# A change to a kernel

A Trainium2 kernel in raw Bass. Each change is traced through the code before it is run; then its result is given, and at the end why.

## The inputs

From the reference program:

~~~python
D_MODEL = 1024
BATCH = 1
SEQ = 512
DEPTH = 2
GRID_W = 64
CTX_LEN = 256
N_MIXERS = 4
Q_BLOCK = 128
ROPE_THETA = 10000.0
NORM_EPS = 1e-6
CONV_WIDTH = 31
CONV_PAD = CONV_WIDTH // 2
GQA_HEADS = 16
GQA_KV_HEADS = 4
GQA_GROUP = GQA_HEADS // GQA_KV_HEADS
GQA_HEAD_DIM = D_MODEL // GQA_HEADS
POOL_WINDOWS = (2, 4, 8, 16)
POOL_GROUP = D_MODEL // len(POOL_WINDOWS)
MLA_HEADS = 16
MLA_NOPE = 64
MLA_ROPE = 32
MLA_V = 64
MLA_QK = MLA_NOPE + MLA_ROPE
MLA_Q_LORA = 768
MLA_KV_LORA = 256
D_FF = 4 * D_MODEL
N_CONV = (DEPTH + 3) // N_MIXERS
N_GQA = (DEPTH + 2) // N_MIXERS
N_POOL = (DEPTH + 1) // N_MIXERS
N_MLA = DEPTH // N_MIXERS
DEPTH_2 = 1
EPS = 1e-6
CHUNK = 128
GM_GROUPS = 8
GM_GROUP_DIM = 64
GM_WIDTH = GM_GROUPS * GM_GROUP_DIM
WINDOW = 128
Q_HEADS = 8
KV_HEADS = 2
Q_PER_KV = Q_HEADS // KV_HEADS
HEAD_DIM = 64
ATTN_WIDTH = Q_HEADS * HEAD_DIM
KV_WIDTH = KV_HEADS * HEAD_DIM
REL_BUCKETS = 32
REL_MAX_EXACT = REL_BUCKETS // 2
REL_MAX_DIST = 128
TOP_K = 2
def setup_inputs(seed=0):
    out = dict(first_inputs(seed))
    for name, value in second_inputs(seed + 1).items():
        if name != "x":
            out[name + "_2"] = value
    return out
def setup_inputs(seed=0):
    import zlib
    import numpy as np
    out = dict(_drawn_inputs(seed))
    spreads = {}
    factors = {'ctx': 2.958,
     'norm1_g': 3.973,
     'conv_b_dw': 4.95,
     'conv_ln_g': 2.813,
     'conv_ln_b': 4.475,
     'gqa_q_norm': 8.0,
     'gqa_k_norm': 8.0,
     'attn_norm_g_2': 3.785,
     'gm_v_norm_g_2': 6.774,
     'gm_b_spatial_2': 4.823,
     'attn_sinks_2': 45.508,
     'ffn_norm_g_2': 3.121,
     'router_group_b_2': 4.605,
     'router_expert_b_2': 21.621}
    for name, (base, spread) in spreads.items():
        noise = np.random.default_rng([zlib.crc32(name.encode()), seed]).standard_normal(out[name].shape)
        drawn = base * np.exp(spread * noise) if base else spread * noise
        out[name] = __import__('jax').numpy.asarray(drawn.astype(out[name].dtype))
    for name, factor in factors.items():
        out[name] = (out[name] * factor).astype(out[name].dtype)
    return out
~~~

## The kernel

This version passes the check below. Parts that the changes do not touch are left out, as marked.

~~~python
from contextlib import ExitStack, contextmanager
import numpy as np
import concourse.bass as bass
from concourse import mybir
F32 = mybir.dt.float32
F32R = mybir.dt.float32r
I32 = mybir.dt.int32
U32 = mybir.dt.uint32
ALU = mybir.AluOpType
ACT = mybir.ActivationFunctionType
AX = mybir.AxisListType
P = 128
D = 1024
KT = D // P
CTX, LAT = 256, 512
# ... lines 16 to 23 left out
N_EXP, E_FF = 16, 512
SLOTS_MAX = N_EXP + (2 * LAT - N_EXP) // P
LIST = SLOTS_MAX + 1
QK_UNITS = 12
AL_OF_POOL = (2, 5)
Y_OF_POOL = (1, 3, 5, 7)
NORMS = 6
# ... lines 31 to 36 stand in the diff
PE_TAPS = (0, 6, 6, 6, 6, 6, 6, 9)
CHUNKS_OF_TILE = ((5, 6, 7), (8, 9), (10, 11), (12, 13), (14, 15), (16,), (17,), (18, 19, 20, 21, 22, 23))
(M_ID, M_MEAN, M_ROT, M_DUP0, M_DUP1, M_TRI, M_ONE, M_FLIP) = range(8)
N_MATS = 8
def shape_constants():
# ... lines 42 to 44 left out
    m[M_MEAN] = 1.0 / D
# ... lines 46 to 64 left out
    half = BUCKETS // 2
# ... lines 66 to 85 left out
    ramp = np.zeros((P, 64), np.float32)
# ... lines 87 to 92 left out
class Program:
    def __init__(self, eng, chain=None, counts="cgqu"):
        self.eng, self.chain, self.counts = eng, chain, counts
        self.n = {"c": 0, "g": 0, "q": 0, "u": 0}
        self.r = {"c": 0, "g": 0, "q": 0, "u": 0}
    def at(self, key, more=0):
        return self.n[key] + more + self.r[key]
    def step(self, ins):
        ins.then_inc(self.chain, 1)
        self.n["c"] += 1
        self.eng.wait_ge(self.chain, self.at("c"))
# ... lines 104 to 106 left out
    def loop(self, count, start=0, **per):
        assert per.get("g", 0) % RING == 0
        per = {k: v for k, v in per.items() if k in self.counts}
        n0, r0 = dict(self.n), dict(self.r)
# ... lines 111 to 122 left out
def _build(nc, ctx, A, out):
    place = [16512]
    def region(nbytes):
        at = place[0]
# ... lines 127 to 129 left out
    def sb(name, shape, dt=F32, at=None):
        size = int(np.prod(shape[1:])) * 4
        size += -size % 32
        return nc.alloc_sbuf_tensor_at(name, shape, dt, offset=region(size) if at is None else at)
# ... lines 134 to 137 left out
    S = Sems()
    x = sb("x", [P, KT, TOK])
    ah_at = region(KT * TOK * 4)
# ... lines 141 to 143 left out
    h_at = region(4 * 4 * TOK * 4)
# ... lines 145 to 156 left out
    e_at = region(20480)
# ... lines 158 to 211 left out
    st2 = sb("st2", [P, 2, 32], at=e_at + 18432)
    sinks = sb("sinks", [P, 8], at=e_at + 18688)
    gst = sb("gst", [P, 16], at=e_at + 18720)
# ... lines 215 to 217 left out
    one_hot = sb("one_hot", [BUCKETS + 1, 3 * P], at=u_at + 12320)
    rel_line = sb("rel_line", [8, 3 * P], at=u_at + 13856)
    bs_rows = sb("bs_rows", [8, P], at=u_at + 15392)
# ... lines 221 to 236 stand in the diff
    rb = sb("rb", [P, 20], at=h_at + 35456)
    ramp = sb("ramp", [P, 64], at=h_at + 35552)
    ids = sb("ids", [P, 4], I32, h_at + 35808)
    lg = sb("lg", [P, 4, 20], at=h_at + 35840)
    rt = sb("rt", [P, 24, 64], at=h_at + 36160)
    pos_i = sb("pos_i", [P, 8], U32, h_at + 42304)
    idx_all = sb("idx_all", [P, LIST], I32, h_at + 42336)
    idx1 = sb("idx1", [P, 1], U32, h_at + 42464)
    meta = sb("meta", [P, 32], I32, h_at + 42496)
# ... lines 246 to 252 left out
    acc = [pb("acc0"), pb("acc1")]
    pa, pbk = pb("pa"), pb("pb")
# ... lines 255 to 257 left out
    yo_d = nc.dram_tensor("expert_rows_dram", [LIST * P, D], F32, kind="Internal").ap()
# ... lines 259 to 261 left out
    def token_cols(bank, c0=0):
# ... lines 263 to 303 left out
    def feed_forward(e, up, down, up_steps=0, beside=None):
        def at(place):
            if beside and place in beside:
                beside[place]()
# ... lines 308 to 314 left out
        with e.loop(3, g=16, q=16, u=24, c=8 * up_steps) as i:
# ... lines 316 to 336 left out
    def load_slot(e, src, k):
        r = e.n["g"] % RING
        e.eng.wait_ge(S["lo_ready"], e.at("q", 1 - RING))
        e.eng.dma_start(raw[r][:, :].rearrange("p (k n) -> p k n", k=k),
                        src.rearrange("(k p) n -> p k n", p=P)).then_inc(S[f"raw_in{r}"], 16)
    def split_high(e):
# ... lines 343 to 345 left out
        e.eng.activation(whi[e.n["q"] % 2][:, :], raw[r][:, :], ACT.Copy).then_inc(S["hi_ready"], 1)
# ... lines 347 to 350 left out
    def split_low(e):
        b = e.n["q"] % 2
        e.eng.wait_ge(S["hi_ready"], e.at("q", 1))
        e.eng.tensor_tensor(wlo[b][:, :], raw[e.n["g"] % RING][:, :], whi[b][:, :].bitcast(F32),
                            ALU.subtract).then_inc(S["lo_ready"], 1)
    def run_group(e, group, first=None, last=None, operand=None, per_tile=1):
        keys = [g[0] for g in group]
        ins = None
# ... lines 359 to 392 left out
        bank = acc[e.n["u"] % 2]
# ... lines 394 to 425 left out
    def free_unit(e, ins, then_read=False):
# ... lines 427 to 436 left out
    def norm_act(e, n, k, segs, k_root, split=True, early=None, affine=None):
        c0 = segs[0][0]
        total = square_sum[n == NORMS - 1]
        for i in range(KT):
            e.eng.wait_ge(S["acc_free"], e.at("u", 2 if n == 0 else 3 - KT + i))
# ... lines 442 to 450 left out
        for i in range(KT):
# ... lines 452 to 460 left out
            e.eng.activation(ah[:, i, c0:TOK], y[:, i, c0:TOK], ACT.Copy).then_inc(S["ah_ready"], 1)
            if k and i == KT - 3:
                early()
    def y_tile(e, i, segs, n, scale, shift):
        for s0, s1, v in segs:
            src, gain, bias = scaled[i % 3][:, s0:s1], msc[:, scale, i:i + 1, v], mod[:, i + shift:i + shift + 1, v]
# ... lines 467 to 471 left out
    def add_squares(e, n, segs):
        c0 = segs[0][0]
        total = square_sum[n == NORMS - 1][:, c0:TOK]
        for i in range(1, KT - 1):
# ... lines 476 to 478 left out
            e.eng.tensor_tensor(total, total, squares[(i - 1) % 2][:, c0:TOK], ALU.add).then_inc(S["sq_added"], 1)
    def spread_mean(e, n, segs, k_root):
        blocks = range(segs[0][0] // P, TOK // P)
        total, last = square_sum[n == NORMS - 1], squares[(KT - 2) % 2]
# ... lines 483 to 499 left out
    def low_tile(e, k, segs, i):
        c0 = segs[0][0]
# ... lines 502 to 528 left out
    def norm_dve(e, stats, segs, k_spread, operand=None, affine=None, gain=None):
        c0 = segs[0][0]
# ... lines 531 to 540 left out
        def by_root(i):
            e.eng.tensor_tensor(scaled[i % 3][:, c0:TOK], x[:, i, c0:TOK], token_cols(pa, c0), ALU.mult
# ... lines 543 to 545 left out
        for i in range(KT):
            if i in AL_OF_POOL:
                e.eng.wait_ge(S["ah_ready"], KT * operand + i + 1)
            else:
# ... lines 550 to 555 stand in the diff
    @block.sync
    def _(sp):
        e = Program(sp, counts="gq")
        sp.dma_start(xin[:, 0:NB_C, :], A["ctx"][0].rearrange("(b p) d -> p b d", p=P)).then_inc(S["x_in"], 16)
        sp.dma_start(xin[:, NB_C:, :], A["x"][0].rearrange("(b p) d -> p b d", p=P)).then_inc(S["x_in"], 16)
        pw1, pw2 = A["conv_w_pw1"][0], A["conv_w_pw2"][0]
        def load_pw(q):
            r = q % RING
            if q >= RING:
                sp.wait_ge(S["lo_ready"], q + 1 - RING)
            if q < 2 * KT:
                at = q // 2 * P + q % 2 * D
                src = pw1[:, at:at + P]
            else:
                src = pw2[:, (q - 2 * KT) * P:(q - 2 * KT) * P + P]
            sp.dma_start(raw[r][:, :].rearrange("p (k n) -> p k n", k=KT),
                         src.rearrange("(k p) n -> p k n", p=P)).then_inc(S[f"raw_in{r}"], 16)
# ... lines 573 to 588 left out
        def load_ff(layer, beside=None):
            up = A["w_ff1"][layer]
            down = A["w_ff2"][layer]
# ... lines 592 to 600 left out
        def prepare_loads():
            operand_done(e, 5)
            sp.wait_ge(S["mask_row"], 1)
            for dst, src in ((rel[0:BUCKETS, :], A["rel_bias_2"]), (one_hot[:, :], A["one_hot"]),
                             (ws_in[:, :, :], A["gm_w_spatial_2"][0].rearrange("g t s -> t g s")),
                             (bs_rows[:, :], A["gm_b_spatial_2"][0]), (group[:, :], A["group"])):
                sp.dma_start(dst, src).then_inc(S["prep_in"], 16)
        def prepare_line():
            sp.wait_ge(S["line_ready"], 1)
            sp.dma_start(rel_t.ap(), rel_line[:, :]).then_inc(S["line_out"], 16)
            sp.wait_ge(S["line_out"], 16)
            sp.dma_start(bias_rev[:, :, :], bass.AP(rel_t, 0, [[1, P], [3 * P, 8], [1, 2 * P]])).then_inc(S["rev_in"], 16)
        load_ff(1, {"after the first chunk": prepare_loads, "after the last up": prepare_line})
        sp.dma_start(gvn[:, :], A["gm_v_norm_g_2"].to_broadcast([P, LAT])).then_inc(S["gains_in"], 16)
        sp.dma_start(sinks[:, :], A["attn_sinks_2"].to_broadcast([P, 8])).then_inc(S["gains_in"], 16)
        w_in = A["w_in_2"][0]
        slots(e, 4, lambda i: load_slot(e, w_in[:, i * P:i * P + P], KT))
        slots(e, 4, lambda i: load_slot(e, w_in[256 * i:256 * i + 256, 512:1024], 2))
        slots(e, 22, lambda i: load_slot(e, w_in[:, bass.ds(i * P + 1024, P)], KT))
        with e.loop(2, g=4, q=4) as i:
            for s in range(2):
                for w in ("w_proj_a_2", "w_proj_b_2"):
                    load_slot(e, A[w][0][:, bass.ds(i * 512 + s * 256, 256)], 4)
# ... lines 624 to 629 stand in the diff
            sp.dma_start(rw[:, :, 4 + 4 * g:8 + 4 * g],
                         A["router_expert_w_2"][0, g].rearrange("(k p) n -> p k n", p=P)).then_inc(S["route_in"], 16)
        sp.dma_start(rb[:, 0:4], A["router_group_b_2"].to_broadcast([P, 4])).then_inc(S["route_in"], 16)
        sp.dma_start(rb[:, 4:20], A["router_expert_b_2"].rearrange("l g e -> l (g e)").to_broadcast([P, 16])
                     ).then_inc(S["route_in"], 16)
        sp.dma_start(ramp[:, :], A["ramp"]).then_inc(S["route_in"], 16)
        sp.dma_start(ids[:, :], A["ids"]).then_inc(S["route_in"], 16)
        sp.dma_start(fgain[:, :], A["final_norm_g_2"].rearrange("(a d) -> a d", a=1).to_broadcast([P, D])
# ... lines 638 to 657 stand in the diff
        sp.wait_ge(S["stored"], 16 * NB_L)
    @block.scalar
    def _(act):
# ... lines 661 to 663 left out
        act.dma_start(mats[:, :, :], A["mats"].rearrange("n p q -> p n q")).then_inc(S["mats_in"], 16)
        act.dma_start(vec_rows[0:96, 0, :], A["b_mod"].rearrange("l (m p) -> (l m) p", p=P)).then_inc(S["consts_in"], 16)
        row = 0
        for name, count in vectors:
            src = A[name].rearrange("(c p) -> c p", p=P) if name == "c_ctx" else \
                A[name].rearrange("l (c p) -> (l c) p", p=P)
            act.dma_start(vec_rows[row:row + 8 * count, 1, :], src).then_inc(S["consts_in"], 16)
# ... lines 671 to 674 left out
        act.dma_start(rope[:, :, :], A["rope"].rearrange("n p t -> p n t")).then_inc(S["consts_in"], 16)
        for n, name in enumerate(("gqa_q_norm", "gqa_k_norm")):
            for h in range(2):
                act.dma_start(qk_gain[HD * h:HD * h + HD, n:n + 1],
                              A[name].rearrange("l (d o) -> (l d) o", o=1)).then_inc(S["consts_in"], 16)
# ... lines 680 to 684 left out
        def copy_row(n, bank):
            act.wait_ge(S["mod_used"], n * 4 + 4)
            act.activation(mod_row[n % 2][:, :], bank, ACT.Copy).then_inc(S["mod_copied"], 1)
# ... lines 688 to 696 left out
        def take_taps(i):
# ... lines 698 to 702 left out
            act.activation(taps[i % 2][:, TAPS:TAPS + 1], cols[:, bias:bias + 1], ACT.Copy).then_inc(S["taps_ready"], 1)
# ... lines 704 to 712 left out
        for i in range(KT):
            act.wait_ge(S["acc_ready"], u0 + 2 * i + 2)
            if i:
                act.wait_ge(S["glu_done"], i)
            act.activation(sig[:, :], token_cols(acc[1]), ACT.Sigmoid).then_inc(S["sig_ready"], 1)
# ... lines 718 to 745 left out
        for i in range(KT):
# ... lines 747 to 750 left out
            act.activation(ah[:, i, :], y[:, i, :], ACT.Copy).then_inc(S["ah_ready"], 1)
# ... lines 752 to 762 left out
        act.dma_start(head_pick[:, :], A["head_pick"]).then_inc(S["heads_in"], 16)
        act.dma_start(head_spread[:, :, :], A["head_spread"]).then_inc(S["heads_in"], 16)
        u0 = e.n["u"]
        def take_q(n):
            rows, t = q_place(n - 2, 1)
            act.wait_ge(S["acc_ready"], u0 + n + 1)
            act.activation(qf[rows, t, :], acc[(u0 + n) % 2][HD:P, 512:1024], ACT.Copy).then_inc(S["q_second"], 1)
        def take_v(j):
            act.wait_ge(S["acc_ready"], u0 + 10 + j + 1)
            act.activation(v_rows[j][:, :], token_cols(acc[(u0 + j) % 2]), ACT.Copy).then_inc(S["v_out"], 1)
        for slot in range(2, 14):
# ... lines 774 to 779 left out
            for n in of_product(slot - 2):
                src, _, width = qk_list[n]
                act.wait_ge(S["acc_free"], u0 + slot - 2 + 3)
# ... lines 783 to 785 left out
                act.activation(qk_square[n % 4][:, 0:width], src, ACT.Square).then_inc(S["qk_squared"], 1)
# ... lines 787 to 803 left out
        for m in range(64):
            n, h = m // 2, m % 2
            if not copied_by_vector(m):
                act.wait_ge(S["turned"], m + 1)
# ... lines 808 to 810 left out
                act.activation(prt[2 * (n // 4 % 2) + h][:, :, qb * P:qb * P + P],
                               pa[:, 0:TOK].rearrange("p (k q) -> p k q", q=P), ACT.Copy).then_inc(S["prt_act"], 1)
# ... lines 813 to 823 left out
        act.wait_ge(S["acc_free"], e.at("u", 6 + 2))
# ... lines 825 to 830 left out
        for j in range(16 + 3):
# ... lines 832 to 835 left out
            if j >= 3:
                act.wait_ge(S["acc_free"], u0 + j - 3 + 3)
# ... lines 838 to 852 left out
        with e.loop(2, g=4, q=4, u=8) as i:
# ... lines 854 to 858 left out
        slots(e, KT, high, units=0)
        e.n["u"] += KT
        norm_act(e, 5, 6, LATENT, 9, split=False)
# ... lines 862 to 878 stand in the diff
                           ).then_inc(S["fin_sq"], 1)
            root(e, 10 + b, fin_s[:, 4 + b:5 + b])
    @block.gpsimd
    def _(pool):
# ... lines 883 to 907 left out
        pool.dma_start(yo_d.rearrange("(j p) d -> p j d", p=P),
                       zero_rows[:, :].unsqueeze(1).to_broadcast([P, LIST, D])).then_inc(S["rows_zeroed"], 16)
# ... lines 910 to 947 left out
        slots(e, KT, low, units=0)
        slots(e, KT, low, units=0)
        add_squares(e, 5, LATENT)
        pool.wait_ge(S["acc_free"], U_TOTAL + 2)
# ... lines 952 to 957 left out
        for n in range(2 * NB_L):
            pool.indirect_dma_start(
                out=list_d, out_offset=bass.IndirectOffsetOnAxis(ap=pos_i[:, n:n + 1], axis=0),
                in_=ids[:, n % NB_L:n % NB_L + 1], in_offset=None).then_inc(S["scattered"], 16)
        pool.wait_ge(S["scattered"], 16 * 2 * NB_L)
        pool.dma_start(idx_all[:, :], list_d.rearrange("(j p) o -> p (j o)", p=P)).then_inc(S["idx_in"], 16)
# ... lines 964 to 981 stand in the diff
                    out=ga[2 * n + k][:, :], out_offset=None, in_=yo_d,
                    in_offset=bass.IndirectOffsetOnAxis(ap=pos_i[:, k * NB_L + n:k * NB_L + n + 1], axis=0)
                ).then_inc(S[f"rows_in{n}"], 16)
    @block.vector
    def _(dve):
        e = Program(dve, S["dve_chain"])
        TT, TS, STT = dve.tensor_tensor, dve.tensor_scalar, dve.scalar_tensor_tensor
        dve.sem_inc(S["acc_free"], 2)
        dve.memset(silu_c[:, :, :], 0.0).then_inc(S["pad_zeroed"], 1)
        for b in range(2):
            ins = dve.memset(upb[b][:, :], 0.0)
# ... lines 993 to 999 stand in the diff
        TT(mod_pick[:, :], mats[:, M_ID, 0:2], mats[:, M_ID, HD:HD + 2], ALU.add).then_inc(S["mod_pick_ready"], 1)
        for b in range(NB_C + NB_L):
# ... lines 1002 to 1004 left out
        for n, rows in enumerate((96, 88, 120, 128)):
            ins = dve.tensor_copy(cols[:, P * n:P * n + rows], pbk[:, P * n:P * n + rows])
        ins.then_inc(S["cols_ready"], 1)
        dve.wait_ge(S["cols_ready"], 1)
        def modulation(n0, n, turned):
            dve.wait_ge(S["mod_turned"], n0 + n)
# ... lines 1011 to 1022 left out
        def gated(i):
# ... lines 1024 to 1029 left out
            dve.sem_inc(S["acc_free"], 2)
            e.n["u"] += 2
        def tile_modulation(i):
            first, last = (4 if i == 0 else CHUNKS_OF_TILE[i][0]), CHUNKS_OF_TILE[i][-1]
            at = 512 + 32 * (i % 2)
            modulation(first, last + 1 - first, pa[:, at:at + 8 * (last + 1 - first)])
        def conv_tile(i):
# ... lines 1037 to 1047 left out
            if PE_TAPS[i]:
                dve.wait_ge(S["conv_summed"], i)
                STT(out=csum[1][:, :], in0=here[:, 1:1 + wide], scalar=part[:, 1:2], in1=pbk[:, 0:wide],
                    op0=ALU.mult, op1=ALU.add).then_inc(S["conv_taken"], 1)
# ... lines 1052 to 1056 left out
            for t in range(2, by_vector):
                if t > 3:
                    dve.wait_ge(S["dve_chain"], e.at("c", -1))
                STT(out=csum[t % 2][:, :], in0=here[:, t:t + wide], scalar=part[:, t:t + 1], in1=csum[t % 2][:, :],
                    op0=ALU.mult, op1=ALU.add).then_inc(S["dve_chain"], 1)
# ... lines 1062 to 1066 left out
            TT(cv[:, i, CTX:TOK], csum[0][:, CTX + PAD:], csum[1][:, CTX + PAD:], ALU.add).then_inc(S["cv_ready"], 1)
# ... lines 1068 to 1096 left out
        def mlp(layer, segs, beside=None):
            c0 = segs[0][0]
# ... lines 1099 to 1105 left out
            def down(chunk, j, b):
                for n in (2 * j, 2 * j + 1):
                    bank = take_unit(e)
                    for s0, s1, v in segs:
                        g = layer * 48 + 40 + n
                        ins = STT(out=x[:, n, s0:s1], in0=bank[:, CTX + s0:CTX + s1], scalar=mod[:, g, v:v + 1],
                                  in1=x[:, n, s0:s1], op0=ALU.mult, op1=ALU.add)
                    free_unit(e, ins)
# ... lines 1114 to 1140 left out
        dve.sem_inc(S["acc_free"], 2)
        def scale_pair(n):
            src, at, width = qk_list[n]
# ... lines 1144 to 1152 left out
        for n in range(QK_UNITS):
# ... lines 1154 to 1157 left out
            src = qk_list[n][0]
# ... lines 1159 to 1185 left out
        def take_heads(i, h, low_part):
            rows, t = head_place(i, h)
            o = pbk[HD * h:HD * h + HD, 512 * (i % 2):512 * (i % 2) + LAT]
            hi, lo = ah[rows, t, CTX:TOK], al[rows, t, CTX:TOK]
# ... lines 1190 to 1237 left out
        def keep(dst, n=None):
            bank = take_unit(e)
            src = bank[:, 512:1024]
# ... lines 1241 to 1312 left out
        def take_head2(h):
# ... lines 1314 to 1316 left out
            hi, lo = ah[rows, 4 + h // 2, CTX:TOK], al[rows, 4 + h // 2, CTX:TOK]
            e.step(dve.tensor_copy(hi, o))
            TT(lo, o, hi.bitcast(F32), ALU.subtract).then_inc(S["heads2_taken"], 1)
# ... lines 1320 to 1333 left out
        with e.loop(2, g=4, q=4, u=8, c=8) as i:
# ... lines 1335 to 1356 left out
        for b in range(NB_L):
            bank = take_unit(e)
            free_unit(e, dve.tensor_copy(hn[:, b, :], bank[:, :]), then_read=True)
            dve.sem_inc(S["hn_ready"], 1)
# ... lines 1361 to 1364 left out
        def spread(ap, n):
            return ap.unsqueeze(2).to_broadcast([P, ap.shape[1], n])
# ... lines 1367 to 1386 left out
        e.step(STT(out=el2, in0=oh_1, scalar=NEG, in1=el, op0=ALU.mult, op1=ALU.add))
        first_of_max(oh_2, el2, m2, line(6), rt[:, 7, 0:4])
        TT(rt[:, 0, 16:20], m2, m1, ALU.subtract).then_inc(S["route_args"], 1)
        pick = [rt[:, 11 + k, 0:64].rearrange("p (b n) -> p b n", b=4) for k in range(3)]
        for k, oh in enumerate((oh_1, oh_2)):
            e.step(TT(pick[k].rearrange("p b (g e) -> p b g e", g=4), oh_g.unsqueeze(3).to_broadcast([P, 4, 4, 4]),
                      oh.unsqueeze(2).to_broadcast([P, 4, 4, 4]), ALU.mult))
        TT(pick[2], pick[0], pick[1], ALU.add).then_inc(S["picks_ready"], 1)
        dve.wait_ge(S["route_exp"], 1)
        e.step(dve.tensor_reduce(rt[:, 7, 4:8], line(1), AX.X, ALU.add))
        e.step(TS(rt[:, 7, 8:12], rt[:, 1, 16:20], 1.0, None, ALU.add))
        e.step(dve.reciprocal(rt[:, 7, 12:16], rt[:, 7, 4:8]))
        e.step(dve.reciprocal(rt[:, 7, 16:20], rt[:, 7, 8:12]))
        e.step(TT(wk[:, 0, :], rt[:, 7, 12:16], rt[:, 7, 16:20], ALU.mult))
        e.step(TT(wk[:, 1, :], wk[:, 0, :], rt[:, 1, 16:20], ALU.mult))
# ... lines 1402 to 1454 stand in the diff
                       op0=ALU.mult, op1=ALU.add))
            STT(out=osum[b][:, :], in0=ga[2 * b + 1][:, :], scalar=wk[:, 1, b:b + 1], in1=osum[b][:, :],
                op0=ALU.mult, op1=ALU.add).then_inc(S["osum_ready"], 1)
        add_experts(0)
        for b in range(NB_L):
# ... lines 1460 to 1462 left out
            e.step(TS(fin_s[:, 4 + b:5 + b], fin_s[:, b:b + 1], 1.0 / D, EPS, ALU.mult, ALU.add))
# ... lines 1464 to 1466 left out
                op0=ALU.mult, op1=ALU.mult).then_inc(S["final_ready"], 1)
    @block.tensor
    def _(pe):
# ... lines 1470 to 1477 stand in the diff
        def turn_unit(rows):
            pe.wait_ge(S["acc_free"], e.at("u", 1))
            for k in range(KT):
                ins = pe.transpose(acc[e.n["u"] % 2][:, k * P:k * P + P], rows(k), ident)
            ins.then_inc(S["acc_ready"], 1)
# ... lines 1483 to 1489 left out
        def mod_chunk(n, bank, after_product=False):
# ... lines 1491 to 1517 left out
        def project(i, after=None):
# ... lines 1519 to 1581 left out
        def tile(segs, hi=ah, lo=al, **kw):
            return lambda i: product(e, hi, lo, segs, **kw)
        first_and_rest(FULL, KT, 1)
        def mlp(segs, hidden0, operand, beside=None):
            def down(chunk, j, b):
                if j == 0:
                    pe.wait_ge(S["hid_ready"], chunk * 4 + (hidden0 + 4))
                product(e, hid_hi[b], hid_lo[b], segs, k=4)
# ... lines 1590 to 1691 left out
        def prepare_tables():
            pe.wait_ge(S["prep_in"], 80)
            pe.wait_ge(S["mask_row"], 1)
            pe.matmul(pbk[0:8, 0:3 * P], rel[:, :], one_hot[:, :], start=True, stop=True).then_inc(S["rel_ready"], 1)
# ... lines 1696 to 1724 left out
        pe.wait_ge(S["acc_free"], e.at("u", 1))
# ... lines 1726 to 1728 left out
        pe.wait_ge(S["acc_free"], e.at("u", 2))
# ... lines 1730 to 1732 left out
        with e.loop(4, g=4, q=4, u=4) as i:
# ... lines 1734 to 1781 left out
        with e.loop(2, g=4, q=4, u=8) as i:
# ... lines 1783 to 1787 left out
        slots(e, KT, tile([(0, LAT, 0)], mh, ml, out0=512))
# ... lines 1789 to 1799 left out
        both = rt[:, 13, 0:64].rearrange("p (b n) -> p b n", b=4)
        for b in range(NB_L):
            for c in range(b + 1):
                pe.matmul(pbk[:, 512 + 16 * b:528 + 16 * b], mats[:, M_TRI if c == b else M_ONE, :], both[:, c, :],
                          start=c == 0, stop=c == b)
        for c in range(NB_L):
            ins = pe.matmul(pbk[:, 576:592], mats[:, M_ONE, :], both[:, c, :], start=c == 0, stop=c == NB_L - 1)
# ... lines 1807 to 1845 stand in the diff
         'gm_b_spatial_2', 'attn_sinks_2', 'rel_bias_2', 'w_proj_a_2', 'w_proj_b_2', 'w_out_2',
         'ffn_norm_g_2', 'router_group_w_2', 'router_group_b_2', 'router_expert_w_2', 'router_expert_b_2',
         'expert_w_gate_2', 'expert_w_up_2', 'expert_w_down_2', 'final_norm_g_2']
# ... lines 1849 to 1860 left out
~~~

## The check

Each version is built for the chip and then run in the instruction-level simulator with its race detector on. The run must end, and the outputs must be finite and agree with the reference within bounds. A version can fail by a data race, a semaphore race, a deadlock, NaN or inf, wrong values, a read of memory that it has not written, or a refusal by the build. The simulator fills memory that was never written with NaN and refuses most reads of bytes that still belong to an earlier tile.

## Change 1, to the kernel above

~~~diff
--- before.py
+++ after.py
@@ -31,6 +31,10 @@
 RING = 4
 BUCKETS = 32
 WIN = 128
+E_SLOTS = 12
+SPLIT_DOWN = 2
+E_SPLITS = 8 + SPLIT_DOWN
+E_HIGHS = 5
 C_BMOD, C_VEC, C_TAP_A, C_TAP_B = 0, 128, 256, 384
 (V_N1, V_N1B, V_N2, V_N2B, V_CB, V_LG, V_LB, V_C, V_CC, V_AN, V_FN) = range(11)
 TAP_SPLIT = 15
@@ -221,16 +225,20 @@
     group = sb("group", [8, 4 * P], at=u_at + 15904)
     mh = sb("mh", [P, KT, LAT], F32R, u_at)
     ml = sb("ml", [P, KT, LAT], F32R, e_at)
-    wg = sb("wg", [P, KT, E_FF], at=ah_at)
-    wu = sb("wu", [P, KT, E_FF], at=ah_at + 16384)
-    wd = sb("wd", [P, 4, D], at=ah_at + 32768)
+    expert_pair = [sb(f"expert_pair{r}", [P, 2 * D], at=ah_at + 8192 * r) for r in range(E_SLOTS // 2)]
+    expert_in = [sb(f"expert_in{r}", [P, D], at=ah_at + 4096 * r) for r in range(E_SLOTS)]
+    expert_lo = [sb(f"expert_lo{r}", [P, D], F32R, ah_at + 4096 * r) for r in range(E_SLOTS)]
+    expert_hi = [sb(f"expert_hi{b}", [P, D], F32R, e_at + 4096 * b) for b in range(E_HIGHS)]
     ht = sb("ht", [P, NB_L, D], at=raw_at)
     fgain = sb("fgain", [P, D], at=whi_at)
     hn = sb("hn", [P, NB_L, D], at=h_at)
     xg = sb("xg", [P, D], at=h_at + 16384)
-    xgt = sb("xgt", [P, KT, P], at=h_at + 20480)
+    xgt_hi = sb("xgt_hi", [P, KT, P], F32R, h_at + 20480)
+    xgt_lo = sb("xgt_lo", [P, KT, P], F32R, h_at + 43008)
     gate_s = sb("gate_s", [P, E_FF], at=h_at + 24576)
     hidt = sb("hidt", [P, E_FF], at=h_at + 26624)
+    hidT_hi = sb("hidT_hi", [P, 4, P], F32R, h_at + 28672)
+    hidT_lo = sb("hidT_lo", [P, 4, P], F32R, h_at + 47104)
     hidT = sb("hidT", [P, 4, P], at=h_at + 28672)
     yo = sb("yo", [P, D], at=h_at + 30720)
     rw = sb("rw", [P, KT, 20], at=h_at + 34816)
@@ -550,6 +558,34 @@
                 low_tile(e, operand, segs, i).then_inc(S["al_by_vector"], 1)
             if i + 3 < KT:
                 by_root(i + 3)
+    FIRST = (None, 0)
+    def count_of(i, each, more):
+        loop, ahead = i
+        return ahead * each + more if loop is None else loop * each + (ahead * each + more)
+    def next_to(i, more):
+        return (i[0], i[1] + more)
+    def weights_done(i, s):
+        return s + 1 if i is FIRST else count_of(i, E_SLOTS, s - 3)
+    def split_number(i, s):
+        return s if i is FIRST else count_of(i, E_SPLITS, s - SPLIT_DOWN)
+    def high_buffer(i, s):
+        return expert_hi[(s if i is FIRST else 8 + s) % E_HIGHS]
+    def expert_load(e, ex, s):
+        if s < 8:
+            src = A["expert_w_gate_2" if s < 4 else "expert_w_up_2"][0, ex].rearrange("e (p k) n -> p (e k n)", k=KT)
+        else:
+            src = A["expert_w_down_2"][0, ex].rearrange("e (p k) n -> p (e k n)", k=4)
+        e.eng.dma_start(expert_pair[s // 2][:, :], src[:, s % 4 * D:s % 4 * D + 2 * D]
+                        ).then_inc(S[f"expert_in{s // 2}"], 16)
+    def expert_high(e, i, s, n):
+        e.eng.wait_ge(S[f"expert_in{s // 2}"], count_of(i, 16, 16 if s < 8 else 0))
+        if i is not FIRST or n >= E_HIGHS:
+            e.eng.wait_ge(S["weights_used"], weights_done(i, n - E_HIGHS))
+        e.eng.activation(high_buffer(i, n)[:, :], expert_in[s][:, :], ACT.Copy).then_inc(S["expert_hi"], 1)
+    def expert_low(e, i, s, n):
+        e.eng.wait_ge(S["expert_hi"], split_number(i, n) + 1)
+        e.eng.tensor_tensor(expert_lo[s][:, :], expert_in[s][:, :], high_buffer(i, n)[:, :].bitcast(F32), ALU.subtract
+                            ).then_inc(S["expert_lo"], 1)
     U_TOTAL = 6 + 16 + 8 + 96 + 12 + 8 + 96 + 28 + 16 + 8
     ctx.enter_context(nc.allow_non_contiguous_dma(reason="short rows of constants"))
     block = ctx.enter_context(nc.Block())
@@ -624,6 +660,9 @@
                     e.n["g"] += 1
                     e.n["q"] += 1
         slots(e, KT, lambda i: load_slot(e, A["w_out_2"][0][:, bass.ds(i * P, P)], KT))
+        sp.wait_ge(S["acc_ready"], U_TOTAL - KT)
+        for s in range(0, E_SLOTS, 2):
+            expert_load(e, slice(0, 1), s)
         sp.wait_ge(S["acc_ready"], U_TOTAL)
         sp.dma_start(rw[:, :, 0:4], A["router_group_w_2"][0].rearrange("(k p) n -> p k n", p=P)).then_inc(S["route_in"], 16)
         for g in range(4):
@@ -638,20 +677,22 @@
                      ).then_inc(S["route_in"], 16)
         sp.wait_ge(S["hn_ready"], NB_L)
         sp.dma_start(hn_d.rearrange("(b p) d -> p b d", p=P), hn[:, :, :]).then_inc(S["hn_out"], 16)
+        for s in range(0, 8, 2):
+            sp.wait_ge(S["weights_used"], s + 2)
+            expert_load(e, slice(1, 2), s)
         sp.wait_ge(S["meta_ready"], 1)
-        n_blocks = sp.value_load(meta[0:1, LIST:LIST + 1], min_val=2 * LAT // P, max_val=SLOTS_MAX)
-        with sp.Fori(0, n_blocks) as i:
-            ex = sp.value_load(meta[0:1, bass.ds(i, 1)], min_val=0, max_val=N_EXP - 1)
-            sp.wait_ge(S["gate_done"], i + 1)
-            sp.dma_start(wg[:, :, :], A["expert_w_gate_2"][0, bass.ds(ex, 1)].rearrange(
-                "e (p k) n -> p (e k) n", k=KT)).then_inc(S["wg_in"], 16)
-            sp.wait_ge(S["xg_in"], i * 16 + 16)
-            sp.wait_ge(S["up_done"], i + 1)
-            sp.dma_start(wu[:, :, :], A["expert_w_up_2"][0, bass.ds(ex, 1)].rearrange(
-                "e (p k) n -> p (e k) n", k=KT)).then_inc(S["wu_in"], 16)
-            sp.wait_ge(S["down_done"], i + 1)
-            sp.dma_start(wd[:, :, :], A["expert_w_down_2"][0, bass.ds(ex, 1)].rearrange(
-                "e (p k) n -> p (e k) n", k=4)).then_inc(S["wd_in"], 16)
+        more = sp.value_load(meta[0:1, LIST:LIST + 1], min_val=N_EXP - 2, max_val=SLOTS_MAX - 2)
+        def expert_of(i):
+            return bass.ds(sp.value_load(meta[0:1, bass.ds(count_of(i, 1, 0), 1)], min_val=0, max_val=N_EXP - 1), 1)
+        def load_parts(i, parts):
+            ex = expert_of(i)
+            for s in parts:
+                sp.wait_ge(S["weights_used"], weights_done(next_to(i, -1 if s < 8 else 0), s + 1))
+                expert_load(e, ex, s)
+        with sp.Fori(0, more) as i:
+            load_parts((i, 2), range(0, 8, 2))
+            load_parts((i, 1), range(8, E_SLOTS, 2))
+        load_parts((more, 1), range(8, E_SLOTS, 2))
         for b in range(NB_L):
             sp.wait_ge(S["final_ready"], b + 1)
             sp.dma_start(out[0, b * P:b * P + P, :], osum[b][:, :]).then_inc(S["stored"], 16)
@@ -862,17 +903,57 @@
         act.wait_ge(S["route_args"], 1)
         act.activation(rt[:, 1, 0:20], rt[:, 0, 0:20], ACT.Exp).then_inc(S["route_exp"], 1)
         act.sem_inc(S["yo_out"], 16)
+        def rows_high(i):
+            act.wait_ge(S["xg_turned"], count_of(i, 1, 1))
+            act.activation(xgt_hi[:, :, :], pa[:, :].rearrange("p (k q) -> p k q", q=P), ACT.Copy
+                           ).then_inc(S["xgt_hi"], 1)
+        def silu(i):
+            act.wait_ge(S["weights_used"], weights_done(i, 3))
+            if i is not FIRST:
+                act.wait_ge(S["hidt_ready"], count_of(i, 1, 0))
+            act.activation(gate_s[:, :], acc[0][:, 0:E_FF], ACT.Silu).then_inc(S["silu_gate"], 1)
+        def out_half(i):
+            act.wait_ge(S["down_done"], count_of(i, 1, 1))
+            act.wait_ge(S["yo_out"], count_of(i, 16, 16))
+            act.activation(yo[:, 0:512], pbk[:, 0:512], ACT.Copy).then_inc(S["yo_act"], 1)
+        def out_rows(i):
+            act.wait_ge(S["yo_act"], count_of(i, 1, 1))
+            act.wait_ge(S["yo_dve"], count_of(i, 1, 1))
+            act.dma_start(yo_d[bass.ds(count_of(i, P, 0), P), :], yo[:, :]).then_inc(S["yo_out"], 16)
+        def expert_first():
+            expert_high(e, FIRST, 0, 0)
+            rows_high(FIRST)
+            for s in range(1, 8):
+                expert_high(e, FIRST, s, s)
+            silu(FIRST)
+        def expert_pass(i, rows_out):
+            expert_high(e, i, 0, 0)
+            rows_high(i)
+            for s in range(1, 4):
+                expert_high(e, i, s, s)
+            if rows_out:
+                out_half(next_to(i, -2))
+            for s in range(4, 6):
+                expert_high(e, i, s, s)
+            if rows_out:
+                out_rows(next_to(i, -2))
+            for s in range(6, 8):
+                expert_high(e, i, s, s)
+            silu(i)
+            for s in range(8, 8 + SPLIT_DOWN):
+                expert_high(e, i, s, s)
+        expert_first()
+        expert_pass((None, 1), False)
         act.wait_ge(S["meta_ready"], 1)
-        n_blocks = act.value_load(meta[0:1, LIST:LIST + 1], min_val=2 * LAT // P, max_val=SLOTS_MAX)
-        with act.Fori(0, n_blocks) as i:
-            act.wait_ge(S["gate_done"], i + 2)
-            act.activation(gate_s[:, :], acc[0][:, 0:E_FF], ACT.Silu).then_inc(S["silu_gate"], 1)
-            act.wait_ge(S["down_done"], i + 2)
-            act.wait_ge(S["yo_out"], i * 16 + 16)
-            act.activation(yo[:, 0:512], pbk[:, 0:512], ACT.Copy).then_inc(S["yo_act"], 1)
-            act.wait_ge(S["yo_act"], i + 1)
-            act.wait_ge(S["yo_dve"], i + 2)
-            act.dma_start(yo_d[bass.ds(i * P, P), :], yo[:, :]).then_inc(S["yo_out"], 16)
+        more = act.value_load(meta[0:1, LIST:LIST + 1], min_val=N_EXP - 2, max_val=SLOTS_MAX - 2)
+        with act.Fori(0, more) as i:
+            expert_pass((i, 2), True)
+        for n in range(SPLIT_DOWN):
+            expert_high(e, (more, 2), 8 + n, n)
+        out_half((more, 0))
+        out_rows((more, 0))
+        out_half((more, 1))
+        out_rows((more, 1))
         for b in range(NB_L):
             act.wait_ge(S["osum_ready"], b + 1)
             act.activation(ga[2 * b][:, :], osum[b][:, :], ACT.Square, accum_out=fin_s[:, b:b + 1]
@@ -964,18 +1045,17 @@
         pool.wait_ge(S["idx_in"], 16)
         pool.wait_ge(S["hn_out"], 16)
         pool.wait_ge(S["meta_ready"], 1)
-        n_blocks = pool.value_load(meta[0:1, LIST:LIST + 1], min_val=2 * LAT // P, max_val=SLOTS_MAX)
-        with pool.Fori(0, n_blocks + 1) as i:
+        more = pool.value_load(meta[0:1, LIST:LIST + 1], min_val=N_EXP - 2, max_val=SLOTS_MAX - 2)
+        pool.sem_inc(S["xg_free"], 1)
+        with pool.Fori(0, more + 3) as i:
             pool.tensor_copy(idx1[:, :], idx_all[:, column(i)].bitcast(U32)).then_inc(S["idx_ready"], 1)
             pool.wait_ge(S["idx_ready"], i + 1)
-            pool.wait_ge(S["xg_turned"], i + 1)
-            pool.sem_inc(S["gathers"], 1)
+            pool.wait_ge(S["xg_free"], i + 1)
             pool.indirect_dma_start(
                 out=xg[:, :], out_offset=None, in_=hn_d,
                 in_offset=bass.IndirectOffsetOnAxis(ap=idx1[:, 0:1], axis=0)).then_inc(S["xg_in"], 16)
             pool.wait_ge(S["xg_in"], i * 16 + 16)
-        pool.wait_ge(S["yo_out"], (n_blocks + 1) * 16)
-        pool.sem_inc(S["gathers"], 1)
+        pool.wait_ge(S["yo_out"], more * 16 + 48)
         for n in range(NB_L):
             for k in range(2):
                 pool.indirect_dma_start(
@@ -993,7 +1073,6 @@
         e.step(ins)
         e.step(dve.memset(mean_pick[:, :], 0.0))
         dve.memset(mean_pick[:, 5:6], 1.0 / D).then_inc(S["mean_pick_ready"], 1)
-        dve.sem_inc(S["yo_dve"], 1)
         dve.sem_inc(S["heads_taken"], 4)
         dve.sem_inc(S["heads2_taken"], 2)
         dve.wait_ge(S["mats_in"], 16)
@@ -1402,53 +1481,92 @@
         dve.wait_ge(S["ranks_done"], 1)
         n16 = rt[:, 14, 0:16]
         e.step(dve.tensor_copy(n16, pbk[:, 576:592]))
-        e.step(TT(rt[:, 15, 0:64].rearrange("p (n k) -> p n k", k=4), spread(n16, 4),
-                  ramp[:, 48:52].unsqueeze(1).to_broadcast([P, 16, 4]), ALU.is_gt))
+        e.step(TT(rt[:, 15, 0:48].rearrange("p (n k) -> p n k", k=3), spread(n16, 3),
+                  ramp[:, 49:52].unsqueeze(1).to_broadcast([P, 16, 3]), ALU.is_gt))
         nb, even, odd = rt[:, 16, 0:16], rt[:, 16, 16:32], rt[:, 16, 32:48]
-        e.step(dve.tensor_reduce(nb, rt[:, 15, 0:64].rearrange("p (n k) -> p n k", k=4), AX.X, ALU.add))
+        e.step(dve.tensor_reduce(nb, rt[:, 15, 0:48].rearrange("p (n k) -> p n k", k=3), AX.X, ALU.add))
         src, dst = nb, even
         for shift in (1, 2, 4, 8):
             e.step(dve.tensor_copy(dst[:, 0:shift], src[:, 0:shift]))
             e.step(TT(dst[:, shift:16], src[:, shift:16], src[:, 0:16 - shift], ALU.add))
             src, dst = dst, (odd if dst is even else even)
         upto = src
-        base = rt[:, 17, 0:16]
-        e.step(TT(base, upto, nb, ALU.subtract))
-        e.step(TS(base, base, float(P), None, ALU.mult))
+        base, further = rt[:, 17, 0:16], rt[:, 17, 16:32]
+        e.step(TS(base, ramp[:, 0:16], float(P), 16.0 * P, ALU.mult, ALU.add))
+        e.step(TT(further, upto, nb, ALU.subtract))
+        e.step(TT(further, further, ramp[:, 0:16], ALU.subtract))
+        e.step(TS(further, further, float(P), -float(P), ALU.mult, ALU.add))
+        ranks = pbk[:, 512:576].rearrange("p (b n) -> p b n", b=4)
         where = rt[:, 18, 0:64].rearrange("p (b n) -> p b n", b=4)
-        e.step(TT(where, pbk[:, 512:576].rearrange("p (b n) -> p b n", b=4),
-                  base.unsqueeze(1).to_broadcast([P, 4, 16]), ALU.add))
+        beyond = rt[:, 22, 0:64].rearrange("p (b n) -> p b n", b=4)
+        e.step(TS(beyond, ranks, float(P), None, ALU.is_ge))
+        e.step(TT(beyond, beyond, further.unsqueeze(1).to_broadcast([P, 4, 16]), ALU.mult))
+        e.step(TT(where, ranks, base.unsqueeze(1).to_broadcast([P, 4, 16]), ALU.add))
+        e.step(TT(where, where, beyond, ALU.add))
         prod = rt[:, 19, 0:64].rearrange("p (b n) -> p b n", b=4)
         for k in range(2):
             e.step(TT(prod, pick[k], where, ALU.mult))
             e.step(dve.tensor_reduce(rt[:, 20, 4 * k:4 * k + 4], prod, AX.X, ALU.add))
         dve.tensor_copy(pos_i[:, :], rt[:, 20, 0:8]).then_inc(S["pos_ready"], 1)
-        table = rt[:, 0:6, :].rearrange("p a b -> p (a b)").rearrange("p (j n) -> p j n", n=16)
-        e.step(TT(table, upto.unsqueeze(1).to_broadcast([P, LIST, 16]), spread(ramp[:, 16:16 + LIST], 16), ALU.is_le))
-        e.step(dve.tensor_reduce(rt[:, 21, 0:LIST], table, AX.X, ALU.add))
-        e.step(TS(rt[:, 21, 0:LIST], rt[:, 21, 0:LIST], float(N_EXP - 1), None, ALU.min))
-        e.step(dve.tensor_copy(rt[:, 21, LIST:LIST + 1], upto[:, 15:16]))
+        table = rt[:, 0:2, :].rearrange("p a b -> p (a b)").rearrange("p (j n) -> p j n", n=16)
+        e.step(TT(table, upto.unsqueeze(1).to_broadcast([P, LIST - N_EXP, 16]),
+                  spread(ramp[:, 16:16 + LIST - N_EXP], 16), ALU.is_le))
+        e.step(dve.tensor_reduce(rt[:, 21, N_EXP:LIST], table, AX.X, ALU.add))
+        e.step(TS(rt[:, 21, N_EXP:LIST], rt[:, 21, N_EXP:LIST], float(N_EXP - 1), None, ALU.min))
+        e.step(dve.tensor_copy(rt[:, 21, 0:N_EXP], ramp[:, 16:16 + N_EXP]))
+        e.step(TS(rt[:, 21, LIST:LIST + 1], upto[:, 15:16], float(N_EXP - 2), None, ALU.add))
         dve.tensor_copy(meta[:, 0:LIST + 1], rt[:, 21, 0:LIST + 1]).then_inc(S["meta_ready"], 1)
         for b in range(NB_L):
             bank = take_unit(e)
             free_unit(e, dve.tensor_copy(ht[:, b, :], bank[:, :]))
+        def rows_low(i):
+            dve.wait_ge(S["xgt_hi"], count_of(i, 1, 1))
+            TT(xgt_lo[:, :, :], pa[:, :].rearrange("p (k q) -> p k q", q=P), xgt_hi[:, :, :].bitcast(F32), ALU.subtract
+               ).then_inc(S["xgt_ready"], 1)
+        def hidden(i):
+            dve.wait_ge(S["silu_gate"], count_of(i, 1, 1))
+            dve.wait_ge(S["weights_used"], weights_done(i, 7))
+            TT(hidt[:, :], gate_s[:, :], acc[0][:, 512:1024], ALU.mult).then_inc(S["hidt_ready"], 1)
+        def hidden_turned(i):
+            dve.wait_ge(S["hid_turned"], count_of(i, 1, 1))
+            turned = acc[1][:, 0:E_FF].rearrange("p (k q) -> p k q", q=P)
+            if SPLIT_DOWN < 4:
+                dve.tensor_copy(hidT[:, SPLIT_DOWN:, :], turned[:, SPLIT_DOWN:, :])
+            e.step(dve.tensor_copy(hidT_hi[:, 0:SPLIT_DOWN, :], turned[:, 0:SPLIT_DOWN, :]))
+            TT(hidT_lo[:, 0:SPLIT_DOWN, :], turned[:, 0:SPLIT_DOWN, :], hidT_hi[:, 0:SPLIT_DOWN, :].bitcast(F32),
+               ALU.subtract).then_inc(S["hidT_ready"], 1)
+        def out_half(i):
+            dve.wait_ge(S["down_done"], count_of(i, 1, 1))
+            dve.wait_ge(S["yo_out"], count_of(i, 16, 16))
+            dve.tensor_copy(yo[:, 512:1024], pbk[:, 512:1024]).then_inc(S["yo_dve"], 1)
+        def expert_first():
+            expert_low(e, FIRST, 0, 0)
+            rows_low(FIRST)
+            for s in range(1, 8):
+                expert_low(e, FIRST, s, s)
+            hidden(FIRST)
+        def expert_pass(i, rows_out):
+            expert_low(e, i, 0, 0)
+            rows_low(i)
+            for s in range(1, 4):
+                expert_low(e, i, s, s)
+            if rows_out:
+                out_half(next_to(i, -2))
+            hidden_turned(next_to(i, -1))
+            for s in range(4, 8 + SPLIT_DOWN):
+                expert_low(e, i, s, s)
+            hidden(i)
+        expert_first()
+        expert_pass((None, 1), False)
         dve.wait_ge(S["meta_ready"], 1)
-        n_blocks = dve.value_load(meta[0:1, LIST:LIST + 1], min_val=2 * LAT // P, max_val=SLOTS_MAX)
-        def take_rows(v):
-            dve.wait_ge(S["xg_turned"], v)
-            dve.tensor_copy(xgt[:, :, :], pa[:, :].rearrange("p (k q) -> p k q", q=P)).then_inc(S["xgt_ready"], 1)
-        take_rows(2)
-        with dve.Fori(0, n_blocks) as i:
-            dve.wait_ge(S["silu_gate"], i + 1)
-            dve.wait_ge(S["up_done"], i + 2)
-            TT(hidt[:, :], gate_s[:, :], acc[0][:, 512:1024], ALU.mult).then_inc(S["hidt_ready"], 1)
-            dve.wait_ge(S["hid_turned"], i + 1)
-            dve.tensor_copy(hidT[:, :, :], acc[1][:, 0:E_FF].rearrange("p (k q) -> p k q", q=P)
-                            ).then_inc(S["hidT_ready"], 1)
-            take_rows(i + 3)
-            dve.wait_ge(S["down_done"], i + 2)
-            dve.wait_ge(S["yo_out"], i * 16 + 16)
-            dve.tensor_copy(yo[:, 512:1024], pbk[:, 512:1024]).then_inc(S["yo_dve"], 1)
+        more = dve.value_load(meta[0:1, LIST:LIST + 1], min_val=N_EXP - 2, max_val=SLOTS_MAX - 2)
+        with dve.Fori(0, more) as i:
+            expert_pass((i, 2), True)
+        for n in range(SPLIT_DOWN):
+            expert_low(e, (more, 2), 8 + n, n)
+        out_half((more, 0))
+        hidden_turned((more, 1))
+        out_half((more, 1))
         def add_experts(b):
             dve.wait_ge(S[f"rows_in{b}"], 32)
             e.step(STT(out=osum[b][:, :], in0=ga[2 * b][:, :], scalar=wk[:, 0, b:b + 1], in1=ht[:, b, :],
@@ -1470,8 +1588,6 @@
         e = Program(pe, counts="gqu")
         ident = mats[:, M_ID, :]
         pe.sem_inc(S["split_started"], 2)
-        for name in ("gate_done", "up_done", "down_done", "xg_turned"):
-            pe.sem_inc(S[name], 1)
         pe.wait_ge(S["mats_in"], 16)
         pe.wait_ge(S["mean_pick_ready"], 1)
         pe.wait_ge(S["x_in"], 32)
@@ -1807,39 +1923,69 @@
         ins.then_inc(S["ranks_done"], 1)
         for b in range(NB_L):
             turn_unit(lambda k: x[:, k, CTX + b * P:CTX + b * P + P])
-        pe.wait_ge(S["meta_ready"], 1)
-        n_blocks = pe.value_load(meta[0:1, LIST:LIST + 1], min_val=2 * LAT // P, max_val=SLOTS_MAX)
-        def turn_rows(first, last):
-            for k in range(first, last):
+        pe.wait_ge(S["acc_free"], e.at("u", 2))
+        def turn_rows(i):
+            pe.wait_ge(S["xg_in"], count_of(i, 16, 16))
+            for k in range(KT):
                 ins = pe.transpose(pa[:, k * P:k * P + P], xg[:, :].rearrange("q (p k) -> q k p", k=KT)[:, k, :], ident)
-            if last == KT:
-                ins.then_inc(S["xg_turned"], 1)
-        pe.wait_ge(S["acc_free"], e.at("u", 2))
-        pe.wait_ge(S["xg_in"], 16)
-        turn_rows(0, KT)
-        with pe.Fori(0, n_blocks) as i:
-            pe.wait_ge(S["xgt_ready"], i + 1)
-            for name, w, c0 in (("wg_in", wg, 0), ("wu_in", wu, 512)):
-                pe.wait_ge(S[name], i * 16 + 16)
-                for k in range(KT):
-                    ins = pe.matmul(acc[0][:, c0:c0 + E_FF], xgt[:, k, :], w[:, k, :], start=k == 0, stop=k == KT - 1)
-                ins.then_inc(S["gate_done" if c0 == 0 else "up_done"], 1)
-            pe.wait_ge(S["xg_in"], i * 16 + 32)
-            turn_rows(0, KT // 2)
-            pe.wait_ge(S["hidt_ready"], i + 1)
+            ins.then_inc(S["xg_turned"], 1)
+            pe.sem_inc(S["xg_free"], 1)
+        def up_slot(i, s):
+            pe.wait_ge(S["expert_lo"], split_number(i, s) + 1)
+            hi, lo = high_buffer(i, s), expert_lo[s]
+            bank = acc[0][:, 512 * (s // 4):512 * (s // 4) + 512]
+            for t in range(2):
+                k = 2 * (s % 4) + t
+                for j, (a, w) in enumerate(((xgt_hi, hi), (xgt_hi, lo), (xgt_lo, hi))):
+                    ins = pe.matmul(bank, a[:, k, :], w[:, 512 * t:512 * t + 512], start=k == 0 and j == 0,
+                                    stop=k == KT - 1 and j == 2)
+            ins.then_inc(S["weights_used"], 1)
+        def turn_hidden(i):
+            pe.wait_ge(S["hidt_ready"], count_of(i, 1, 1))
             for k in range(4):
                 ins = pe.transpose(acc[1][:, k * P:k * P + P],
                                    hidt[:, :].rearrange("q (p k) -> q k p", k=4)[:, k, :], ident)
             ins.then_inc(S["hid_turned"], 1)
-            turn_rows(KT // 2, KT)
-            pe.wait_ge(S["hidT_ready"], i + 1)
-            pe.wait_ge(S["wd_in"], i * 16 + 16)
-            pe.wait_ge(S["yo_dve"], i + 1)
+        def down_slot(i, k, n):
+            if k < SPLIT_DOWN:
+                pe.wait_ge(S["expert_lo"], split_number(i, n) + 1)
+                hi, lo = high_buffer(i, n), expert_lo[8 + k]
+                terms = ((hidT_hi, hi), (hidT_hi, lo), (hidT_lo, hi))
+            else:
+                pe.wait_ge(S[f"expert_in{4 + k // 2}"], count_of(i, 16, 0))
+                terms = ((hidT, expert_in[8 + k]),)
             for half in range(2):
-                for k in range(4):
-                    ins = pe.matmul(pbk[:, 512 * half:512 * half + 512], hidT[:, k, :],
-                                    wd[:, k, 512 * half:512 * half + 512], start=k == 0, stop=k == 3)
-            ins.then_inc(S["down_done"], 1)
+                for j, (a, w) in enumerate(terms):
+                    ins = pe.matmul(pbk[:, 512 * half:512 * half + 512], a[:, k, :], w[:, 512 * half:512 * half + 512],
+                                    start=k == 0 and j == 0, stop=k == 3 and j == len(terms) - 1)
+            ins.then_inc(S["weights_used"], 1)
+        def down(i, n0, taken):
+            pe.wait_ge(S["hidT_ready"], count_of(i, 1, 0))
+            if taken:
+                pe.wait_ge(S["yo_act"], count_of(i, 1, -1))
+                pe.wait_ge(S["yo_dve"], count_of(i, 1, -1))
+            for k in range(4):
+                down_slot(i, k, n0 + k)
+            pe.sem_inc(S["down_done"], 1)
+        turn_rows(FIRST)
+        pe.wait_ge(S["xgt_ready"], 1)
+        for s in range(8):
+            up_slot(FIRST, s)
+        turn_rows((None, 1))
+        turn_hidden(FIRST)
+        def expert_pass(i, taken):
+            pe.wait_ge(S["xgt_ready"], count_of(i, 1, 1))
+            for s in range(8):
+                up_slot(i, s)
+            turn_rows(next_to(i, 1))
+            down(i, 8, taken)
+            turn_hidden(i)
+        expert_pass((None, 1), False)
+        pe.wait_ge(S["meta_ready"], 1)
+        more = pe.value_load(meta[0:1, LIST:LIST + 1], min_val=N_EXP - 2, max_val=SLOTS_MAX - 2)
+        with pe.Fori(0, more) as i:
+            expert_pass((i, 2), True)
+        down((more, 2), 0, True)
 _USED = ['x', 'c', 'ctx', 'c_ctx', 'norm1_g', 'norm2_g', 'w_mod', 'b_mod', 'w_ff1', 'w_ff2', 'conv_w_pw1',
          'conv_w_dw', 'conv_b_dw', 'conv_ln_g', 'conv_ln_b', 'conv_w_pw2', 'gqa_w_qkv', 'gqa_q_norm',
          'gqa_k_norm', 'gqa_w_o', 'attn_norm_g_2', 'w_in_2', 'gm_v_norm_g_2', 'gm_w_spatial_2',
~~~

### Trace

1. Hunks in order.
- Constants: 12 slots, 10 splits per pass, 5 high buffers.
- Buffers: `expert_pair`, `expert_in` and `expert_lo` over `ah_at`; `expert_hi` over `e_at`; `xgt_hi/lo` and `hidT_hi/lo` in the h region.
- Helpers: count formulas, loads, high and low splits.
- SP: loads expert 0 after `U_TOTAL - KT`, then expert 1, then a loop of `more` turns.
- ACT: high splits, silu, half of `yo`, row stores.
- Pool: `xg_free` replaces `xg_turned`; `more + 3` gathers.
- DVE: initial `yo_dve` dropped; slots renumbered; low splits and hidden work.
- PE: four initial increments dropped; three-term products; `xg_free` and `down_done` raised by `pe.sem_inc`.

2. Space. Twelve slots of 4096 B are 49152 B, equal to the old wg+wu+wd span. Five high buffers are 20480 B, exactly `region(20480)`. `xgt_lo` covers 43008 to 47104 and `hidT_lo` 47104 to 49152, the end of `4 * 4 * TOK * 4` with TOK 768. `meta` ends at 42624. `xgt_hi` ends at 24576, where `gate_s` starts. `st2`, `sinks` and `gst` lie under `expert_hi[4]` and belong to earlier work. The places of `wk` and `fin_s` are left out.

3. Are the first loads too early for `ah`/`al`? They start when acc_ready reaches U_TOTAL-8, before the w_out products, which read `mh` and `ml`. `norm_act(e, 5, ...)` has `split=False`. Other late readers are in left-out lines; nothing printed reads that span.

4. Split numbering. First: 0..7. Pass 1: `10 + s - 2` = 8..17. Pass (0,2): 18..27. Final down: 18+10·more and the next. Buffers: First s%5, later (8+s)%5, matching the global number modulo 5 since 10 is a multiple of 5.

5. `weights_used`. First gives 1..8, pass 1 gives ups 9..16 and downs 17..20, pass 2 gives 21..32. `weights_done((None,1), s)` = 9+s, correct. High split n=0 in pass 1 waits for 4, which is split 3, the last user of that buffer. In pass 2, n=0 needs 14 and waits for 16; n=4 needs 18 and waits for 20. These are stronger than needed, yet pass 1 reaches 20 without pass 2, so no cycle.

6. Loads. Expert 1, s=0 waits for 2. Loop turn 0: block 2, s=0 waits for 10, when pass 1 has used slots 0 and 1. Down of block 1, s=8 waits for 18, when block 0 has used both. Last: 12·more+18 and +20, also right. Up waits `expert_in` 16, 32, 48; down in pass 1 waits 16, in the tail 16·(more+2). All are reached.

7. Order of passes. PE pass i: ups(i), rows(i+1), down(i-1), hidden turn(i). DVE: out_half(i-2), hidden_turned(i-1), lows 4..9, hidden(i). ACT: silu(i), then highs 8 and 9, which DVE takes before hidden(i). Down of block 1 waits `yo_act` 1 and `yo_dve` 1, given in pass 2 from block 0. Tail: PE waits for more+1, which ACT and DVE give after their splits 8 and 9. No cycle. `yo_out`: 16 initially plus 16·(more+2) equals `more * 16 + 48`.

8. PSUM reuse by the next pass. `acc[0]` is rewritten after PE waited `hidt_ready`. `acc[1]` is rewritten after `hidt_ready` i+1, later than the DVE copy of the previous block. `pa` is read by ACT, then by DVE after `xgt_hi`, and rewritten after `xgt_ready`. These close.

9. Slot arithmetic. `upto` of extra blocks is at most 7, LIST-16 is 8, and the table takes 128 elements of `rt[:, 0:2]`. If ramp[n] is n-16, which `ramp[:, 16:16+LIST]` as slot numbers suggests, base is 128n and a rank of 128 or more lands in slot 16 plus the preceding extras. The lines filling ramp are left out. `more` = extras+14 lies in 14..21. Gathers: more+3, equal to PE's row turns.

10. Does `down_done` certify the product? In `down` the last matmul has `.then_inc(S["weights_used"], 1)`, and then stands `pe.sem_inc(S["down_done"], 1)` with no wait between. The Trainium skill's PSUM page says an increment carried by a sequencer instruction waits only for earlier instructions to be dispatched, and is no completion signal; it must sit on the producing matmul or on a drain. `sem_inc` stands alone, attached to no matmul.

11. Does another wait cover it? Block 0's down ends at weights_used 20. ACT in pass 2, before `out_half(next_to(i, -2))`, has run splits 0..3; n=3 waits `weights_done(i, -2)` = 24-5 = 19. So slot 3 of the down product, which writes both halves of `pbk`, may still be in flight. Then ACT reads `pbk[:, 0:512]`. DVE has seen `expert_hi` only up to n=3, so 19 also. Neither side has the 20. In the tail, ACT's `out_half((more, 1))` has nothing but `down_done` and `yo_out`; the final down is again uncovered. A read of `pbk` beside a matmul write into the same bank and quadrants follows.

12. `xg_free` has the same form: `ins.then_inc(S["xg_turned"], 1)` is followed by `pe.sem_inc(S["xg_free"], 1)`. Pool at i=1 waits `xg_free` 2 (its own 1 plus PE's 1) and lets the gather overwrite `xg`, while the eight transposes may still read it. The old code waited on `xg_turned`, attached to the transpose. Pool's only other wait there is `idx_ready`, its own. Nothing orders the overwrite. This one is met first, at the second gather.

13. Could one semaphore be met by different increments? Pool's initial 1 on `xg_free` precedes its first wait in program order, and PE's first increment needs xg_in 16, later than that wait. That is sound apart from step 12.

14. The counts, addresses and pass order hold. The defect is the two bare increments on the tensor queue: first `xg` overwritten by the gather, then `pbk` read before the last down matmul has finished. The forecast is a data race. The doubt is whether the simulator places a bare `sem_inc` after the engine's earlier work; if it does, the version would likely pass.

Verdict before the run: it fails with a data race (chance of passing: 42 in 100).

### Result

The version read memory that it had not written, or went out of bounds.

~~~text
RuntimeError: Attempt to read data for sbuf tensor expert_in0_160 (id: 117) accessed memory that's potentially conflicting with
  - expert_pair0_154 (line 137, 
~~~

## Trying a fix

The message, cut after "line 137, ", names `expert_in0` (id 117) as the tensor read and `expert_pair0` as the holder of the bytes; 137 belongs to the holder's entry. `expert_load` writes two slots with one DMA through `expert_pair[s // 2]`, at `ah_at + 8192 * r`. `expert_high` then reads them through `expert_in[s]`, a separate tensor at `ah_at + 4096 * r`, into which nothing is ever written. Slot 0 shows it first. The line that declares `expert_in` by `sb` set it off. No step of the trace found this. `expert_low` and the plain terms of `down_slot` make the same slip, for every slot. The reads need the tensor that the DMA wrote. Defining `expert_in[r]` as a half of its pair mends all three readers, keeps one load per pair, and alters no address or count.

~~~diff
--- before.py
+++ after.py
@@ -227,5 +227,5 @@
     ml = sb("ml", [P, KT, LAT], F32R, e_at)
     expert_pair = [sb(f"expert_pair{r}", [P, 2 * D], at=ah_at + 8192 * r) for r in range(E_SLOTS // 2)]
-    expert_in = [sb(f"expert_in{r}", [P, D], at=ah_at + 4096 * r) for r in range(E_SLOTS)]
+    expert_in = [expert_pair[r // 2][:, r % 2 * D:r % 2 * D + D] for r in range(E_SLOTS)]
     expert_lo = [sb(f"expert_lo{r}", [P, D], F32R, ah_at + 4096 * r) for r in range(E_SLOTS)]
     expert_hi = [sb(f"expert_hi{b}", [P, D], F32R, e_at + 4096 * b) for b in range(E_HIGHS)]
~~~

Each `expert_in[r]` now covers the same 4096 bytes under the name that the load wrote, and its later slices are slices of an access pattern, as elsewhere. `expert_lo` still overwrites one half while the other is read through the pair, which needs ownership kept by byte. The larger risk is a second fault: the bare `pe.sem_inc` of `xg_free` and `down_done`, steps 10 to 12, was not reached before. That keeps the odds near even. Chance of passing: 56 in 100.

The patched version failed with a data race.

~~~text
RaceCondition: Single-core race (core 0)
WRITE(xg_180) without proper synchronization with prior op READ(xg_180) which is PE instruction #8998, but this WRITE is only synchronized with PE instructions through #8997. The current op is SDMA packets on SWDGE queue 0 (qPoolDynamic) engines 0,1,2,3,4,5,6,7,8,9,10,11,12,13,14,15 (#12 on engine 0).
Prior Instruction I-13802 :  PE Matmult wait:S[xg_in]>=16 out=[dt.float32@pa_set:[[1024, 128], [1, 128]]] in=[dt.float32@mats_60_set:[[1024, 128], [1, 128]], dt.float32@xg_180_set:[[1024, 128], [8, 128]]] start_tensor_calc=True stop_tensor_calc=True is_transpose=True tile_size=(128, 128) tile_position=(0, 0) 
[cut]
~~~

### A second try, on top of the first

The alias refusal is gone, so the first cause was right; a fault it hid now shows. It is that of step 12. The message sets the gather's write of `xg` against PE #8998, a transpose behind `xg_in` >= 16, and says the write is ordered only through #8997. The bare `pe.sem_inc` of `xg_free` can run before the transposes finish. `down_done` has the same slip, as steps 10 and 11 say. PE must first wait for the attached counts: `xg_turned`, and `weights_used` at 20, 12·loop + 32 and 12·more + 24, which is `weights_done(i, n0 + 3)`. One more stale order stands in `hidden_turned`: `e.step` fixes its count at build, yet sits inside `dve.Fori`, so from the second turn its wait is already met. Counting `hidT_ready` twice per block replaces it.

~~~diff
--- before.py
+++ after.py
@@ -1533,5 +1533,6 @@
             if SPLIT_DOWN < 4:
                 dve.tensor_copy(hidT[:, SPLIT_DOWN:, :], turned[:, SPLIT_DOWN:, :])
-            e.step(dve.tensor_copy(hidT_hi[:, 0:SPLIT_DOWN, :], turned[:, 0:SPLIT_DOWN, :]))
+            dve.tensor_copy(hidT_hi[:, 0:SPLIT_DOWN, :], turned[:, 0:SPLIT_DOWN, :]).then_inc(S["hidT_ready"], 1)
+            dve.wait_ge(S["hidT_ready"], count_of(i, 2, 1))
             TT(hidT_lo[:, 0:SPLIT_DOWN, :], turned[:, 0:SPLIT_DOWN, :], hidT_hi[:, 0:SPLIT_DOWN, :].bitcast(F32),
                ALU.subtract).then_inc(S["hidT_ready"], 1)
@@ -1930,4 +1931,5 @@
                 ins = pe.transpose(pa[:, k * P:k * P + P], xg[:, :].rearrange("q (p k) -> q k p", k=KT)[:, k, :], ident)
             ins.then_inc(S["xg_turned"], 1)
+            pe.wait_ge(S["xg_turned"], count_of(i, 1, 1))
             pe.sem_inc(S["xg_free"], 1)
         def up_slot(i, s):
@@ -1961,5 +1963,5 @@
             ins.then_inc(S["weights_used"], 1)
         def down(i, n0, taken):
-            pe.wait_ge(S["hidT_ready"], count_of(i, 1, 0))
+            pe.wait_ge(S["hidT_ready"], count_of(i, 2, 0))
             if taken:
                 pe.wait_ge(S["yo_act"], count_of(i, 1, -1))
@@ -1967,4 +1969,5 @@
             for k in range(4):
                 down_slot(i, k, n0 + k)
+            pe.wait_ge(S["weights_used"], weights_done(i, n0 + 3))
             pe.sem_inc(S["down_done"], 1)
         turn_rows(FIRST)
~~~

Both bare increments now follow a wait that the attached matmul or transpose increment must satisfy, and PE waits only for its own earlier work, so no cycle arises. `hidT_ready` reaches 2b + 1 after the high copy of block b and 2b + 2 after the low part; PE waits for 2, 2·loop + 4 and 2·more + 4. No semaphore is added, and later `e.step` counts are now true. Faults in left-out lines and the accuracy bounds remain the doubt. Chance of passing: 68 in 100.

The patched version passed the check.

The runs confirm the alias cause and the `xg` race, and the last version passed, though it was not run on a chip. The first patch removes the refusal and the last one the race, but the last adds more order than needed: "PE must first wait" is false, since Pool could wait on the attached `xg_turned`. With PE's own waits, its next instructions are held until the transposes, or the down products, have finished. No run tested the `down_done` or `hidT_ready` hunks alone, so neither is proven. The forecasts guessed at left-out lines.

## Why change 1 failed

The rule for the refusal is the simulator's: for most reads, bytes are to be read under the tensor that last wrote them, or a view of it. The parent kernel loaded and multiplied through one name, for example `wg`. For this fault only the checker objects: the offsets agree, and `expert_high` waits for the full 16, which the Trainium skill's DMA page takes as all data landed.

The second fault is real order. A standalone increment certifies no engine work, unless it sits on or follows a drain after that work, or follows a wait that only that work's completion can satisfy. The parent's Pool waited on the transpose's attached count.

In `hidden_turned` the Trainium skill's VectorE page gives the rule: one Vector instruction may read stale what the instruction before it wrote, so the count waited for must move with the loop.

The trace in hindsight. Step 2 is right in its sums but stopped short. It added up the new spans, "Twelve slots of 4096 B are 49152 B", and did not ask under which tensor each span is written and read. Step 6 then matched `expert_in` counts to loads without comparing the tensor names. Setting `expert_load` beside `expert_high`, and both beside their own `sb(...)` lines, shows a read whose name has no writer.

The counts recomputed in steps 4 to 6 and 11 hold, including 19 waited against 20 needed. Step 12 was borne out once the alias was mended: the next run stopped at the gather into `xg`. The `down_done` half, steps 10 and 11, was reported by no run; the patched version mends it too. Step 14 is false where it names the two bare increments as the defect, since the name conflict stopped the run first, and where it says that the counts hold, since the count waited for in `hidden_turned` does not. Its forecast of a data race therefore fitted the second run and missed the first.

The trace also passed over `e.step` in `hidden_turned`, whose count is fixed at build although the line runs inside `dve.Fori`. No run reported it.

To carry over. When a change lays several separately allocated tensors over the same bytes, check for each read that the last writer of those bytes used the same tensor or a view of it; for most reads, equal addresses and a proper wait do not satisfy this simulator. Then check that each increment which frees a buffer used by compute is attached to the work that used it or to a later compute instruction of the same engine, sits on or follows a drain after it, or follows a wait that implies that the work has finished.
